# A change to a kernel

A Trainium2 kernel in raw Bass. Each change is traced through the code before it is run; then its result is given, and at the end why.

## The inputs

From the reference program:

~~~python
D_MODEL = 2048
BATCH = 1
SEQ = 256
DEPTH = 1
DIFF_HEADS = 8
DIFF_D = 64
NSA_HEADS = 8
NSA_KV = 2
NSA_GROUP = NSA_HEADS // NSA_KV
NSA_DK = 128
NSA_DV = 128
CMP_LEN = 32
CMP_STRIDE = 16
CMP_HIDDEN = 256
SLC_LEN = 64
SLC_TOPK = 16
WINDOW = 512
N_BUCKETS = 32
MAX_DISTANCE = 128
D_FF = 5632
CONV_W = 3
Q_BLOCK = 128
EPS = 1e-6
NEG = -1e30
FORCE = 1e30
TINY = 1e-30
DIFF_QK = DIFF_HEADS * 2 * DIFF_D
DIFF_V = DIFF_HEADS * 2 * DIFF_D
NSA_Q = NSA_HEADS * NSA_DK
NSA_K = NSA_KV * NSA_DK
NSA_V = NSA_KV * NSA_DV
N_GATES = NSA_HEADS * 3
SPLIT_SIZES = (DIFF_QK, DIFF_QK, DIFF_V, NSA_Q, NSA_K, NSA_V, NSA_K, NSA_V, NSA_K, NSA_V, N_GATES)
IN_COLS = 2 * DIFF_QK + DIFF_V + NSA_Q + 3 * (NSA_K + NSA_V) + N_GATES
MIX_WIDTH = DIFF_HEADS * 2 * DIFF_D + NSA_HEADS * NSA_DV
ATTN_WIDTH = D_MODEL // 2
HEAD_DIM = 64
N_Q_HEADS = ATTN_WIDTH // HEAD_DIM
N_KV_HEADS = 2
GROUP = N_Q_HEADS // N_KV_HEADS
KV_WIDTH = N_KV_HEADS * HEAD_DIM
WINDOW_2 = 128
BLOCK = 128
def setup_inputs(seed=0):
    out = dict(first_inputs(seed))
    for name, value in second_inputs(seed + 1).items():
        if name != "x":
            out[name + "_2"] = value
    return out
def setup_inputs(seed=0):
    import zlib
    import numpy as np
    out = dict(_drawn_inputs(seed))
    spreads = {}
    factors = {'lambda_q2': 8.0,
     'cmp_pos_k': 8.0,
     'conv_b': 5.884,
     'rnn_lb_logits_2': 8.0,
     'rnn_norm_gain_2': 3.908}
    for name, (base, spread) in spreads.items():
        noise = np.random.default_rng([zlib.crc32(name.encode()), seed]).standard_normal(out[name].shape)
        drawn = base * np.exp(spread * noise) if base else spread * noise
        out[name] = __import__('jax').numpy.asarray(drawn.astype(out[name].dtype))
    for name, factor in factors.items():
        out[name] = (out[name] * factor).astype(out[name].dtype)
    return out
~~~

## The kernel

This version passes the check below. Parts that the changes do not touch are left out, as marked.

~~~python
import math
import numpy as np
import concourse.bass as bass
from concourse import mybir
from contextlib import ExitStack
F32 = mybir.dt.float32
F32R = mybir.dt.float32r
ALU = mybir.AluOpType
ACT = mybir.ActivationFunctionType
AX = mybir.AxisListType
P = 128
D = 2048
S = 256
TT = S // P
# ... lines 15 to 18 left out
HD = 8
HN = 8
NKV = 2
GATES = HN * 3
NB_BUCKETS = 32
CMP_LEN, CMP_STRIDE, HID = 32, 16, 256
NC = (S - CMP_LEN) // CMP_STRIDE + 1
LAM_INIT = 0.8 - 0.6 * math.exp(0.0)
C_DQ, C_DK, C_DV, C_NQ = 0, 1024, 2048, 3072
C_KC, C_VC, C_KS, C_VS, C_KW, C_VW, C_G = 4096, 4352, 4608, 4864, 5120, 5376, 5632
# ... lines 29 to 32 left out
C_QA, C_KA, C_VA, C_QR, C_FR, C_IR, C_GR = 0, 1024, 1152, 1280, 2304, 3328, 4352
# ... lines 34 to 36 left out
STAGES = 8
SPLITS = 4
AHEAD = 3
TILE = 1024
NW = 512
TC = TILE // NW
FW = 256
FC = TILE // FW
FT = 2 * KC // FC
class Gemm:
    def __init__(self, kind, first, blocks, tiles, acc=0, turned=0):
        self.kind, self.first, self.blocks, self.tiles, self.acc = kind, first, blocks, tiles, acc
        self.turned = turned
def plan():
# ... lines 51 to 55 left out
    for name, kind, blocks, tiles in order:
        out[name] = Gemm(kind, n, blocks, tiles, up if kind == "feat" else acc, int(name in ("up1b", "down1b", "up2b", "down2b")))
        assert n % STAGES == 0
        n += blocks * tiles
        if kind == "tok":
            acc += blocks
        if kind == "feat":
            up += blocks
# ... lines 64 to 69 left out
def shape_constants():
    i = np.arange(P)
    c = {}
    c["ident"] = np.eye(P, dtype=np.float32)
    c["flip"] = np.eye(P, dtype=np.float32)[::-1].copy()
    onehot = np.zeros((NB_BUCKETS, SK), np.float32)
    for m in range(S):
        onehot[buckets(S - 1 - m), m] = 1.0
    c["onehot"] = onehot
    far = np.full((P, SK), 1e34, np.float32)
    for q in range(P):
        for lo, hi, off in ((0, 128, 0), (128, 256, 256), (256, 384, 256)):
            for col in range(lo, hi):
                d = off + q - col if lo != 0 else q - col
                if 0 <= d < P:
                    far[q, col] = d
    c["far"] = far
    ends = np.zeros((P, TT, NC), np.float32)
    for t in range(TT):
# ... lines 89 to 94 stand in the diff
    u, t = i[:, None], i[None, :]
    for n, ln in enumerate(LEVELS):
        mid = t // (2 * ln) * (2 * ln) + ln
        sums[:, n, :] = np.where(t >= mid, (u >= mid) & (u <= t), (u > t) & (u < mid))
        same = u // (2 * ln) == t // (2 * ln)
        keep[:, n, :] = same & (u % (2 * ln) < ln) & (t % (2 * ln) >= ln)
    sums[:, 7, :] = u > t
    sums[:, 8, :] = u <= t
    keep[:, 7, :] = u == t
    c["sums"] = sums
    c["keep"] = keep
    return c
def layout(a):
    return a
def build(nc, w, out, scratch):
# ... lines 110 to 112 left out
    def ev(name):
        if name not in sems:
            sems[name] = ctx.enter_context(nc.semaphore(name))
        return sems[name]
    with ctx:
        def sb(name, shape, dt=F32, on=ctx):
            return on.enter_context(nc.sbuf_tensor(name, shape, dt))
        stage = sb("stage", [P, STAGES, TILE])
        whi = sb("whi", [P, SPLITS, TILE], F32R)
        wlo = sb("wlo", [P, SPLITS, TILE], F32R)
        x = sb("x", [P, TT, D])
        ident = sb("ident", [P, P])
        grow = sb("grow", [P, D])
        cols = sb("cols", [P, 96])
        posT = sb("posT", [P, 2, CMP_LEN])
        convT = sb("convT", [P, 4, 2 * F1 // P])
        small = sb("small", [P, 24])
        hstat = sb("hstat", [P, 3, 16])
        lbs = sb("lbs", [P, 48])
        half = sb("half", [P, 1])
        parts = sb("parts", [P, TT, 8])
        stat = sb("stat", [P, 2, 16])
        here = ExitStack()
        actT = sb("actT", [P, KC, 2 * S], F32R, here)
        here.close()
        mixer1 = ExitStack()
        QT = sb("QT", [P, 32, S], F32, mixer1)
        proj = sb("proj", [P, TT, IN1], F32, mixer1)
# ... lines 141 to 146 stand in the diff
        probsT = work[:, 6 * SK:8 * SK].rearrange("p (a k) -> p a k", a=2)
        flat = proj[:, :, :].rearrange("p t n -> p (t n)")
        hankel = grow[:, :].rearrange("p (h j) -> p h j", h=8)
        vecs = flat[:, 8192:8192 + 6 * P].rearrange("p (r j) -> p r j", r=6)
        lamv = work[:, 0:256].rearrange("p (a c) -> p a c", a=4)
        tab = work[0:NB_BUCKETS, 512:528]
# ... lines 153 to 162 stand in the diff
        cst = proj[:, 0, C_DK + 384:C_DK + 384 + 3 * HN * TT].rearrange("p (a h t) -> p a h t", a=3, h=HN)
        pcT = probs[0:NC, :, 0:P]
        mixer2 = ExitStack()
        QT2 = sb("QT2", [P, 32, S], F32, mixer2)
        proj2 = sb("proj2", [P, TT, IN2], F32, mixer2)
        far = sb("far", [P, SK], F32, mixer2)
        scores2 = sb("scores2", [P, 2, SK], F32, mixer2)
        probsT2 = sb("probsT2", [P, 2, SK], F32, mixer2)
        sinks = sb("sinks", [P, 2, HA], F32, mixer2)
        sums = sb("sums", [P, 9, P], F32, mixer2)
        keep = sb("keep", [P, 8, P], F32, mixer2)
        logf = sb("logf", [P, TT, HR, P], F32, mixer2)
        fackf = sb("fackf", [P, 2, 8, P], F32, mixer2)
        kcross = sb("kcross", [P, P], F32, mixer2)
        attT = sb("attT", [P, 2, P], F32, mixer2)
        crossT = sb("crossT", [P, P], F32, mixer2)
        mixer2.close()
        kdup = QT2[:, 10:12, :].rearrange("p t (v u d) -> p t v u d", v=NKV, u=2)
# ... lines 181 to 188 left out
        sb("actT_place", [P, KC, 2 * S], F32R, ffn)
        yacc = sb("yacc", [P, TT, D], F32, ffn)
        both = ExitStack()
        gT1 = sb("gT1", [P, 24, 2 * S], F32R, both)
        pre = sb("pre", [P, 4, S + 2], F32, both)
        both.close()
        gT2 = sb("gT2", [P, 32, 2 * S], F32R, ffn)
        ffn.close()
        diag = yacc[:, 0, 0:TT * P].rearrange("p (t q) -> p t q", t=TT)
        lowsum = grow[:, 0:4 * S].rearrange("p (a s) -> p a s", a=4)
        post = grow[:, 4 * S:8 * S].rearrange("p (a s) -> p a s", a=4)
        PS = ctx.enter_context(nc.psum_tensor("PS", [P, 8, 512], F32))
# ... lines 201 to 205 left out
        GAIN = {"n1": 0, "n2": 16, "n3": 32, "n4": 48, "attn": 64, "subln": 72, "rnn": 73, "one": 74}
        C_LB = 76
        def gain_of(turn, c):
            if turn == "mix1":
                at = GAIN["subln"] if c < HD else GAIN["one"]
            elif turn == "mix2":
                at = GAIN["attn"] + c if c < 8 else GAIN["rnn"]
            else:
                at = GAIN[turn] + c
            return cols[:, at:at + 1]
        def src_of(turn, t, c):
            if turn == "mix1":
                at = C_DQ + c * P if c < HD else C_NQ + (c - HD) * P
                return proj[:, t, at:at + P]
            if turn == "mix2":
                at = C_QA + c * P if c < 8 else C_IR + (c - 8) * P
                return proj2[:, t, at:at + P]
# ... lines 223 to 235 left out
        def tok_order(eng, name, tile, take, before, defer, extra, ahead):
# ... lines 237 to 253 left out
            for b in range(2 * pairs, g.blocks):
# ... lines 255 to 257 left out
            if defer:
                return lambda: take(None, g.blocks - 1)
            if ahead is not None:
                ahead()
            if take is not None:
                take(None, g.blocks - 1)
# ... lines 264 to 269 left out
        def turn_at(name, i, s):
            g = G[name]
            k = (g.first + s) // STAGES + 1
            return 16 * k if i is None else i * (2 * g.tiles // STAGES * 16) + 16 * k
        block = ctx.enter_context(nc.Block())
        @block.sync
        def _(sp):
            def tile_in(slot, n, src, dst):
                sp.wait_ge(ev("lo_done"), n + 1)
                sp.dma_start(dst, src).then_inc(ev(f"landed{slot}"), 16)
            def tok_block(name, i, b, base):
                m, k0 = WT[name]
                col, _, _, wd = place(name, i, b)
                for j in range(G[name].tiles):
                    k = k0 + TC * j
                    slot = (b * G[name].tiles + j) % STAGES
                    tile_in(slot, base + j, m[k * P:(k + TC) * P, span(col, wd)].rearrange("(c p) n -> p c n", p=P),
                            stage[:, slot, 0:TC * wd].rearrange("p (c n) -> p c n", c=TC))
            def tok(name):
# ... lines 289 to 293 left out
                for b in range(2 * PAIRS[name], g.blocks):
                    tok_block(name, None, b, g.first + b * g.tiles)
            def feat(name):
                m, c0, other, step = UP[name]
                with sp.Fori(0, G[name].blocks) as i:
                    for j in range(FT):
                        q, kh = j // (FT // 2), j % (FT // 2)
                        src = m[kh * FC * P:(kh + 1) * FC * P, bass.ds(i * step + (c0 + q * other), FW)]
                        tile_in(j, i * FT + (G[name].first + j), src.rearrange("(c p) n -> p c n", p=P),
                                stage[:, j, :].rearrange("p (c n) -> p c n", c=FC))
            tok("in1")
            for j in range(G["cmp"].tiles):
                m = (w["cmp_k_w1"], w["cmp_v_w1"])[j // 8][0]
                r = (j % 8) * FC * P
                tile_in(j % STAGES, G["cmp"].first + j, m[r:r + FC * P, :].rearrange("(c p) n -> p c n", p=P),
                        stage[:, j % STAGES, :].rearrange("p (c n) -> p c n", c=FC))
# ... lines 310 to 318 left out
            feat("up2b")
            tok("down2b")
            for k in range(2 * TT):
                sp.wait_ge(ev("resid"), 3 * 2 * TT + k + 1)
                t, half_ = k // 2, slice((k % 2) * 1024, (k % 2 + 1) * 1024)
                sp.dma_start(out[0, t * P:(t + 1) * P, half_], x[:, t, half_]).then_inc(ev("stored"), 16)
            sp.wait_ge(ev("stored"), 16 * 2 * TT)
        @block.gpsimd
        def _(pool):
            pool.dma_start(tab, w["rel_bias"]).then_inc(ev("tab_in"), 16)
            pool.dma_start(hot, w["onehot"]).then_inc(ev("tab_in"), 16)
            pool.dma_start(flip, w["flip"]).then_inc(ev("flip_in"), 16)
            pool.dma_start(vecs[74:90, 0, :], w["rnn_lb_logits_2"].rearrange("l (r f) -> (l r) f", f=P)).then_inc(ev("more_vecs_in"), 16)
            pool.dma_start(vecs[0:CMP_LEN, 1, :], w["cmp_pos_k"][0]).then_inc(ev("more_vecs_in"), 16)
            pool.dma_start(vecs[CMP_LEN:2 * CMP_LEN, 1, :], w["cmp_pos_v"][0]).then_inc(ev("more_vecs_in"), 16)
# ... lines 334 to 339 stand in the diff
            pool.wait_ge(ev("urow"), 2)
            pool.dma_start(scratch, urow).then_inc(ev("scratch_out"), 16)
            pool.wait_ge(ev("scratch_out"), 16)
            def hankel_rows(k):
                pool.dma_start(hankel, bass.AP(scratch.tensor, 8 * k * SK, [[1, P], [SK, 8], [1, S]])).then_inc(ev("hankel_in"), 16)
            hankel_rows(0)
            pool.wait_ge(ev("half_set"), 1)
            def inv_sqrt(n, dst, src, k):
                pool.wait_ge(ev("var"), n)
                pool.tensor_tensor(dst, src, half[:, 0:1].broadcast_to((P, k)), ALU.pow).then_inc(ev("rstd"), 1)
            inv_sqrt(1, small[:, 4:6], small[:, 2:4], 2)
            pool.wait_ge(ev("bias_mm"), 4)
            hankel_rows(1)
            pool.wait_ge(ev("qt_a"), 1)
            pool.wait_ge(ev("qt_d"), 1)
# ... lines 355 to 366 stand in the diff
            pool.dma_start(keepc[:, 1, :, :], w["cmp_drop"]).then_inc(ev("keep_in"), 16)
            pool.wait_ge(ev("tile_used"), used(G["cmp"].first + G["cmp"].tiles))
            pool.dma_start(grow[:, :], w["post_mix_norm"][0:1, :].broadcast_to((P, D))).then_inc(ev("grow_in"), 16)
            inv_sqrt(2, hstat[:, 2, :], hstat[:, 1, :], 16)
            inv_sqrt(3, small[:, 4:6], small[:, 2:4], 2)
            inv_sqrt(4, small[:, 4:6], small[:, 2:4], 2)
            pool.wait_ge(ev("g_lo"), 1 + 22)
            pool.dma_start(grow[:, :], w["post_ffn_norm"][0:1, :].broadcast_to((P, D))).then_inc(ev("grow_in"), 16)
            inv_sqrt(5, small[:, 4:6], small[:, 2:4], 2)
            pool.wait_ge(ev("resid"), 4 * TT)
            pool.dma_start(grow[:, :], w["mix_post_gain_2"][0:1, :].broadcast_to((P, D))).then_inc(ev("grow_in"), 16)
            pool.dma_start(far[:, :], w["far"]).then_inc(ev("mix2_in"), 16)
            pool.dma_start(sinks[:, 0, :], w["attn_sinks_2"][0:1, :].broadcast_to((P, HA))).then_inc(ev("mix2_in"), 16)
            pool.dma_start(sums[:, :, :], w["sums"]).then_inc(ev("mix2_in"), 16)
            pool.dma_start(keep[:, :, :], w["keep"]).then_inc(ev("mix2_in"), 16)
# ... lines 382 to 400 left out
            pool.dma_start(grow[:, :], w["mlp_post_gain_2"][0:1, :].broadcast_to((P, D))).then_inc(ev("grow_in"), 16)
# ... lines 402 to 409 left out
        def _(act):
            squares = [PS[:, 4 * t:4 * t + 4, :].rearrange("p b n -> p (b n)") for t in range(TT)]
            def first_tiles(name):
                n = G[name].first
                for j in range(AHEAD):
                    act.wait_ge(ev("tile_used"), used(n + j - SPLITS + 1))
                    act.wait_ge(ev(f"landed{j}"), 16 * (n // STAGES + 1))
                    nc.scalar.activation(whi[:, j, :], stage[:, j, :], ACT.Copy).then_inc(ev("hi_done"), 1)
            def tok(name, dst, before=None, defer=False, then_first=None):
                g = G[name]
                junk = PS[:, 4 * (1 - g.turned):4 * (1 - g.turned) + 4, :]
                def tile(i, b, j, n):
                    s = b * g.tiles + j
                    wd = TC * (width(name, b) if i is None else NW)
                    act.wait_ge(ev("tile_used"), used(n - SPLITS + 1))
                    act.wait_ge(ev(f"landed{s % STAGES}"), turn_at(name, i, s))
                    nc.scalar.activation(whi[:, s % SPLITS, 0:wd], stage[:, s % STAGES, 0:wd], ACT.Copy)\
                        .then_inc(ev("hi_done"), 1)
                def take(i, b):
# ... lines 429 to 432 left out
                        act.wait_ge(ev("tile_used"), used((nb + 1) * g.tiles + g.first))
                    act.wait_ge(ev("begun"), 1)
                    if name in NORMED:
                        for t in range(TT):
                            src = yacc[:, t, span(col, wd)] if dst == "squares of sums" else PS[:, 2 * bank + t, 0:wd]
                            last = nc.scalar.activation(junk[:, 2 * bank + t, :], src, ACT.Square, accum_out=parts[:, t, span(nb, 1)])
                        last.then_inc(ev("part"), 1)
                        return
                    for t in range(TT):
                        last = nc.scalar.activation(dst[:, t, span(col, wd)], PS[:, 4 * g.turned + 2 * bank + t, 0:wd], ACT.Copy)
# ... lines 443 to 447 left out
                if name not in NORMED:
                    act.wait_ge(ev("acc_free"), 2 + g.acc + g.blocks)
# ... lines 450 to 457 left out
            def split_turned(turn):
                for c in range(KC):
                    act.wait_ge(ev("turned_" + turn), c // 2 + 1)
                    nc.scalar.activation(actT[:, c, 0:S], PS[:, c // 2, (c % 2) * S:(c % 2 + 1) * S], ACT.Copy,
                                         scale=gain_of(turn, c)).then_inc(ev("acthi_" + turn), 1)
            def feat(name, conv, before=None):
                g = G[name]
                gT = gT1 if conv else gT2
                def tiles(i, js):
                    for j in js:
                        act.wait_ge(ev("tile_used"), used(i * FT + (g.first + j - SPLITS + 1)))
                        act.wait_ge(ev(f"landed{j}"), i * 16 + (g.first // STAGES + 1) * 16)
                        nc.scalar.activation(whi[:, j % SPLITS, :], stage[:, j, :], ACT.Copy).then_inc(ev("hi_done"), 1)
                def low_sums(i, s):
                    act.wait_ge(ev("tile_used"), used(i * FT + (g.first + FT)))
                    nc.scalar.activation(lowsum, PS[:, 4 * (s ^ g.turned):4 * (s ^ g.turned) + 4, S:2 * S], ACT.Copy).then_inc(ev("low_out"), 1)
# ... lines 474 to 482 left out
                def high_parts(i):
                    if conv:
                        act.wait_ge(ev("conv_done"), i + (g.acc + 1))
                        nc.scalar.activation(lowsum[:, 0:2, :], post[:, 0:2, :], ACT.Gelu_apprx_tanh).then_inc(ev("gelu"), 1)
# ... lines 487 to 489 left out
                    nc.scalar.activation(gT[:, span(i * k, k), 0:S], post[:, 0:k, :], ACT.Copy).then_inc(ev("g_hi"), 1)
# ... lines 491 to 504 left out
                with act.Fori(1, g.blocks // 2) as r:
                    one(r * 2, 0, r * 2 - 1)
                    one(r * 2 + 1, 1, r * 2)
                def tail():
                    low_sums(g.blocks - 1, 1)
                    if conv:
                        first_tap(g.blocks - 1)
                    high_parts(g.blocks - 1)
# ... lines 513 to 522 left out
            act.wait_ge(ev("x_in"), 32)
            squares_of_x(0)
            split_turned("n1")
            act.wait_ge(ev("lam_dot"), 1)
            nc.scalar.activation(small[:, 10:12], small[:, 8:10], ACT.Exp)
            nc.scalar.activation(lbs[:, 16:32], lbs[:, 0:16], ACT.Exp).then_inc(ev("early_exp"), 1)
            tok("in1", proj)
            for m in range(0, 16, 2):
                n = TURN1[m]
                act.wait_ge(ev("qt_mm"), m + 1)
                root = 64 ** -0.5 if n < 4 else P ** -0.5 if 8 <= n < 12 else 1.0
                nc.scalar.activation(QT[:, 2 * n:2 * n + 2, :].rearrange("p c s -> p (c s)"), PS[:, m % 8, :], ACT.Copy,
                                     scale=root).then_inc(ev("qt_a"), 1)
            nc.scalar.activation(gates[:, :, :], proj[:, :, C_G:C_G + GATES], ACT.Sigmoid).then_inc(ev("gates_done"), 1)
            def compress(s):
# ... lines 538 to 544 stand in the diff
                compress(s)
                if s < NBR:
                    act.wait_ge(ev("max1"), s + 1)
                    for m in range(2 if s < HD else 1):
                        for q, (lo, hi) in enumerate(((0, P), (P, SK))):
                            last = nc.scalar.activation(scores[:, s % 2, m, lo:hi], scores[:, s % 2, m, lo:hi], ACT.Exp,
                                                        bias=stat[:, s % 2, 2 * m + q:2 * m + q + 1],
                                                        accum_out=stat[:, s % 2, 4 + 2 * m + q:5 + 2 * m + q])
                    last.then_inc(ev("exp1"), 1)
                if s >= 2:
                    act.wait_ge(ev("pt_mm1"), s - 1)
                    if s >= 4:
                        act.wait_ge(ev("pv_mm1"), s - 3)
                    last = nc.scalar.activation(probsT[:, s % 2, :], PS[:, bank_of(4, s - 2), 0:SK], ACT.Copy)
                    if s - 2 >= HD:
                        last = nc.scalar.activation(pcT[:, s % 2, :], PS[0:NC, bank_of(4, s - 2), SK:SK + P], ACT.Copy)
# ... lines 561 to 566 left out
            for n in range(HD * TT):
                h, t = n // TT, n % TT
                last = nc.scalar.activation(work[:, n * P:(n + 1) * P], proj[:, t, C_DQ + h * P:C_DQ + (h + 1) * P], ACT.Square,
# ... lines 570 to 582 left out
            for m, n in enumerate(TURN2):
                if m % 2 == 0:
                    act.wait_ge(ev("qt2_mm"), m + 1)
                    nc.scalar.activation(QT2[:, 2 * n:2 * n + 2, :].rearrange("p c s -> p (c s)"), PS[:, m % 8, :], ACT.Copy,
# ... lines 587 to 594 left out
            for n in range(4):
                act.wait_ge(ev("logf_mm"), n + 1)
                nc.scalar.activation(logf[:, n // 2, 4 * (n % 2):4 * (n % 2) + 4, :].rearrange("p a b -> p (a b)"),
                                     PS[:, n, :], ACT.Copy).then_inc(ev("logf_out"), 1)
# ... lines 599 to 606 left out
            def window_turned(s):
                if 2 <= s < HA + 2:
# ... lines 609 to 611 left out
                    nc.scalar.activation(probsT2[:, s % 2, :], PS[:, 7, 0:SK], ACT.Copy).then_inc(ev("pt_out2"), 1)
            def cross_out(h):
# ... lines 614 to 616 left out
                nc.scalar.activation(crossT[:, :], PS[:, 4, 0:P], ACT.Copy).then_inc(ev("cross_out"), 1)
            def o_out(n):
                h, t = n // TT, n % TT
                act.wait_ge(ev("o_mm"), n + 1)
                nc.scalar.activation(proj2[:, t, C_FR + h * P:C_FR + (h + 1) * P], PS[:, 5, 0:P], ACT.Copy)
# ... lines 622 to 657 left out
        def _(dve):
            def first_tiles(name):
                n = G[name].first
                for j in range(AHEAD):
                    dve.wait_ge(ev("hi_done"), n + j + 1)
                    nc.vector.tensor_tensor(wlo[:, j, :], stage[:, j, :], whi[:, j, :].bitcast(F32), ALU.subtract)\
                        .then_inc(ev("lo_done"), 1)
            def tok(name, add, before=None, extra=None, then_first=None):
                g = G[name]
                def tile(i, b, j, n):
                    s = b * g.tiles + j
                    wd = TC * (width(name, b) if i is None else NW)
                    dve.wait_ge(ev("hi_done"), n + 1)
                    nc.vector.tensor_tensor(wlo[:, s % SPLITS, 0:wd], stage[:, s % STAGES, 0:wd],
                                            whi[:, s % SPLITS, 0:wd].bitcast(F32), ALU.subtract).then_inc(ev("lo_done"), 1)
                def take(i, b):
                    col, nb, bank, wd = place(name, i, b)
                    if add:
                        dve.wait_ge(ev("tile_used"), used((nb + 1) * g.tiles + g.first))
                        for t in range(TT):
                            last = nc.vector.tensor_tensor(yacc[:, t, span(col, wd)], PS[:, 4 * g.turned + 2 * bank + t, 0:wd],
                                                           yacc[:, t, span(col, wd)], ALU.add)
                        last.then_inc(ev("acc_free"), 1)
                    dve.wait_ge(ev("grow_in"), 16 * (NORMED[name] + 1))
                    dve.wait_ge(ev("part"), nb + (4 * NORMED[name] + 1))
                    for t in range(TT):
                        src = yacc[:, t, span(col, wd)] if add else PS[:, 2 * bank + t, 0:wd]
                        last = nc.vector.tensor_tensor(yacc[:, t, span(col, wd)], src, grow[:, span(col, wd)], ALU.mult)
                    if not add:
# ... lines 687 to 689 left out
            def feat(name, conv, before=None):
                g = G[name]
                gT = gT1 if conv else gT2
                def tiles(i, js):
                    for j in js:
                        dve.wait_ge(ev("hi_done"), i * FT + (g.first + j + 1))
                        nc.vector.tensor_tensor(wlo[:, j % SPLITS, :], stage[:, j, :], whi[:, j % SPLITS, :].bitcast(F32),
                                                ALU.subtract).then_inc(ev("lo_done"), 1)
                def join(i, s):
                    dve.wait_ge(ev("low_out"), i + (g.acc + 1))
                    to = pre[:, :, 2:2 + S] if conv else lowsum
                    nc.vector.tensor_tensor(to, PS[:, 4 * (s ^ g.turned):4 * (s ^ g.turned) + 4, 0:S], lowsum, ALU.add).then_inc(ev("pre_done"), 1)
                def taps(i):
                    for tap, name_ in ((1, "tap_mid"), (0, "conv_done")):
# ... lines 704 to 707 left out
                        for a in range(4):
                            f = i * 2 + (2 * (g.acc if name == "up1b" else 0) + a % 2 + F1 // P * (a // 2))
                            last = nc.vector.scalar_tensor_tensor(post[:, a, :], pre[:, a, tap:tap + S],
                                                                  convT[:, tap, span(f, 1)], post[:, a, :],
                                                                  ALU.mult, ALU.add)
# ... lines 713 to 742 left out
                with dve.Fori(1, g.blocks // 2) as r:
                    one(r * 2, 0, r * 2 - 1)
                    one(r * 2 + 1, 1, r * 2)
                def tail():
                    join(g.blocks - 1, 1)
                    if conv:
                        taps(g.blocks - 1)
                    product(g.blocks - 1)
                    low_parts(g.blocks - 1)
                return tail
            def mean_square(k, src, dst, count, ready, n):
                dve.wait_ge(ev(ready), n)
                nc.vector.tensor_scalar(dst, src, 1.0 / count, EPS, ALU.mult, ALU.add).then_inc(ev("var"), 1)
            def root_of_x(k, n):
                dve.wait_ge(ev("ssq"), k)
                me(nc.vector.tensor_reduce(small[:, 0:2], parts[:, :, 4:6], AX.X, ALU.add))
                nc.vector.tensor_scalar(small[:, 2:4], small[:, 0:2], 1.0 / D, EPS, ALU.mult, ALU.add).then_inc(ev("var"), 1)
# ... lines 760 to 769 left out
            def residual(name, n):
                dve.wait_ge(ev("part"), 4 * NORMED[name] + 4)
                me(nc.vector.tensor_reduce(small[:, 0:2], parts[:, :, 0:4], AX.X, ALU.add))
                nc.vector.tensor_scalar(small[:, 2:4], small[:, 0:2], 1.0 / D, EPS, ALU.mult, ALU.add).then_inc(ev("var"), 1)
                dve.wait_ge(ev("rstd"), n)
                for k in range(2 * TT):
                    t, half_ = k // 2, slice((k % 2) * 1024, (k % 2 + 1) * 1024)
                    nc.vector.scalar_tensor_tensor(x[:, t, half_], yacc[:, t, half_], small[:, 4 + t:5 + t], x[:, t, half_],
                                                   ALU.mult, ALU.add).then_inc(ev("resid"), 1)
# ... lines 779 to 782 left out
            dve.sem_inc(ev("lo_done"), STAGES)
# ... lines 784 to 801 left out
            nc.vector.tensor_reduce(small[:, 8:10], lamv[:, 0:2, :], AX.X, ALU.add).then_inc(ev("lam_dot"), 1)
# ... lines 803 to 809 left out
            me(nc.vector.tensor_tensor(lbs[:, 32:40], lbs[:, 16:24], lbs[:, 24:32], ALU.add))
            me(nc.vector.reciprocal(lbs[:, 32:40], lbs[:, 32:40]))
            me(nc.vector.tensor_tensor(lbs[:, 32:40], lbs[:, 16:24], lbs[:, 32:40], ALU.mult))
            me(nc.vector.tensor_scalar(lbs[:, 40:48], lbs[:, 32:40], -1.0, 1.0, ALU.mult, ALU.add))
            def bias_rows(b):
                if b < G["in1"].blocks - 2:
                    return
                for n in range(4 * (b - G["in1"].blocks + 2), 4 * (b - G["in1"].blocks + 3)):
# ... lines 818 to 822 left out
            for m in range(1, 16, 2):
                n = TURN1[m]
                dve.wait_ge(ev("qt_mm"), m + 1)
                root = 64 ** -0.5 if n < 4 else P ** -0.5 if 8 <= n < 12 else 1.0
                nc.vector.tensor_scalar(QT[:, 2 * n:2 * n + 2, :].rearrange("p c s -> p (c s)"), PS[:, m % 8, :], root, None,
                                        ALU.mult).then_inc(ev("qt_d"), 1)
            flat_h = cst.rearrange("p a h t -> p a (h t)")
            flat_p = pcs.rearrange("p h t c -> p (h t) c")
            def wide(k):
                return flat_h[:, k, :].rearrange("p (n o) -> p n o", o=1).broadcast_to((P, HN * TT, NC))
            def masked(src, k, op):
                for t in range(TT):
                    mask = keepc[:, k, t, :].rearrange("p (o c) -> p o c", o=1).broadcast_to((P, HN, NC))
                    last = nc.vector.tensor_tensor(pcs[:, :, t, :], src[:, :, t, :], mask, op)
                me(last)
# ... lines 838 to 844 stand in the diff
                    dve.wait_ge(ev("keep_in"), 32)
                    dve.wait_ge(ev("cmp_mm"), 1)
                    masked(PS[:, 7, 0:256].rearrange("p (h t c) -> p h t c", h=HN, t=TT)[:, :, :, 0:NC], 0, ALU.mult)
                    masked(pcs, 1, ALU.add)
                    me(nc.vector.tensor_reduce(flat_h[:, 0, :], flat_p, AX.X, ALU.max))
                    nc.vector.tensor_tensor(flat_p, flat_p, wide(0), ALU.subtract).then_inc(ev("cmp_shift"), 1)
            def compressed_probs(s):
                if s == 10:
                    dve.wait_ge(ev("cmp_exp"), 1)
                    dve.wait_ge(ev("gates_done"), 1)
                    masked(pcs, 0, ALU.mult)
                    me(nc.vector.tensor_reduce(flat_h[:, 1, :], flat_p, AX.X, ALU.add))
                    me(nc.vector.tensor_scalar(flat_h[:, 1, :], flat_h[:, 1, :], TINY, None, ALU.max))
                    me(nc.vector.reciprocal(flat_h[:, 1, :], flat_h[:, 1, :]))
                    gate0 = gates[:, :, :].rearrange("p t (h b) -> p h t b", b=3)[:, :, :, 0]
                    me(nc.vector.tensor_tensor(cst[:, 2, :, :], cst[:, 1, :, :], gate0, ALU.mult))
                    nc.vector.tensor_tensor(flat_p, flat_p, wide(2), ALU.mult).then_inc(ev("cmp_probs"), 1)
            def front(s):
# ... lines 863 to 868 left out
                me(nc.vector.tensor_tensor(scores[:, s % 2, 0:maps, :], PS[:, 2 * (s % 2):2 * (s % 2) + maps, 0:SK], b, ALU.add))
# ... lines 870 to 873 left out
            def weigh(s):
# ... lines 875 to 878 left out
                if s < HD:
# ... lines 880 to 886 left out
                    for q, (lo, hi) in enumerate(((0, P), (P, SK))):
                        last = nc.vector.scalar_tensor_tensor(probs[:, s % 2, lo:hi], scores[:, s % 2, 1, lo:hi],
                                                              st[:, 10 + q:11 + q], probs[:, s % 2, lo:hi],
                                                              ALU.mult, ALU.add)
# ... lines 891 to 895 left out
            def take_out(s):
                dve.wait_ge(ev("pv_mm1"), s + 1)
                o = PS[:, bank_of(5, s), 0:3 * P].rearrange("p (t d) -> p t d", t=3)
                if s < HD:
                    nc.vector.tensor_copy(proj[:, :, C_DQ + s * P:C_DQ + (s + 1) * P], o[:, 0:TT, :]).then_inc(ev("o_out1"), 1)
                    return
                h, mine = (s - HD) // 2, (s - HD) % 2
                at = [proj[:, t, C_NQ + h * P:C_NQ + (h + 1) * P] for t in range(TT)]
                wt = weights[:, s % 4, :]
                ln["dve"] += 1
                if mine == 0:
                    nc.vector.tensor_copy(at[0], o[:, 2, :]).then_inc(ev("self_dve"), 1)
                    nc.vector.tensor_scalar(at[1], o[:, 1, :], wt[:, 1:2], None, ALU.mult)
                else:
                    nc.vector.tensor_tensor(at[1], o[:, 2, :], at[1], ALU.add).then_inc(ev("self_dve"), 1)
                    nc.vector.scalar_tensor_tensor(at[0], o[:, 0, :], wt[:, 0:1], at[0], ALU.mult, ALU.add)
                dve.wait_ge(ev("self_dve"), ln["dve"])
                nc.vector.scalar_tensor_tensor(at[mine], o[:, mine, :], wt[:, mine:mine + 1], at[mine], ALU.mult, ALU.add)\
# ... lines 914 to 930 left out
            for t in range(TT):
                o = proj[:, t, C_DQ:C_DQ + HD * P].rearrange("p (h d) -> p h d", h=HD)
# ... lines 933 to 948 left out
            dve.wait_ge(ev("acc_free"), 2 + G["in2"].acc + G["in2"].blocks)
            for v in range(NKV):
                src = proj2[:, :, C_KA + v * 64:C_KA + (v + 1) * 64]
                for u in range(2):
                    last = nc.vector.tensor_copy(kdup[:, :, v, u, :], src)
# ... lines 954 to 962 left out
            for h in range(HR):
                f = QT2[:, 24 + h, :]
                nc.vector.tensor_scalar(f, f, lbs[:, 40 + h:41 + h], lbs[:, 32 + h:33 + h], ALU.mult, ALU.add)
# ... lines 966 to 969 left out
            nc.vector.tensor_scalar(QT2[:, 24:32, :], QT2[:, 24:32, :], -1.0, 1.0, ALU.mult, ALU.add).then_inc(ev("key_done"), 1)
            dve.wait_ge(ev("mix2_in"), 64)
            me(nc.vector.tensor_scalar(sinks[:, 1, :], sinks[:, 0, :], -1.0, None, ALU.mult))
            def front2(s):
# ... lines 974 to 977 left out
                me(nc.vector.scalar_tensor_tensor(scores2[:, s % 2, :], far[:, :], slope, PS[:, 6, 0:SK], ALU.mult, ALU.add))
# ... lines 979 to 982 left out
            def weigh2(s):
                dve.wait_ge(ev("exp2"), s + 1)
                st = stat[:, s % 2, :]
                me(nc.vector.tensor_tensor(st[:, 4:6], st[:, 4:6], st[:, 6:8], ALU.add))
# ... lines 987 to 995 left out
            for n in range(NR + 2):
# ... lines 997 to 1003 left out
                if 1 <= n <= NR:
# ... lines 1005 to 1008 left out
                    nc.vector.tensor_reduce(attT[:, (n - 1) % 2, :], attm.rearrange("p l t -> p t l"), AX.X, ALU.add).then_inc(ev("att_out"), 1)
# ... lines 1010 to 1042 left out
        def _(pe):
            def tok(name, lhs, up=None, turned=None, extra=None):
                g, pairs = G[name], PAIRS[name]
                T = g.tiles
                def one(i, b, base):
                    _, nb, bank, wd = place(name, i, b)
                    pe.wait_ge(ev("acc_free"), nb + (g.acc + 1))
                    for j in range(T):
                        if turned is not None and b == 0:
                            pe.wait_ge(ev("actlo_" + turned), max(4, TC * (j + 1)))
                        if up is not None and b == 0 and j == T - (2 if up.startswith("up2") else 1):
                            pe.wait_ge(ev("g_lo"), 1 + G[up].acc + G[up].blocks)
                        s = (b * T + j) % SPLITS
                        pe.wait_ge(ev("lo_done"), base + (j + 1 + STAGES))
# ... lines 1057 to 1065 left out
                        last.then_inc(ev("tile_used"), 1)
                if up is not None:
                    pe.wait_ge(ev("pre_done"), 1 + G[up].acc + G[up].blocks)
                    pe.wait_ge(ev("g_lo"), G[up].acc + G[up].blocks)
# ... lines 1070 to 1073 left out
                for b in range(2 * pairs, g.blocks):
# ... lines 1075 to 1077 left out
            def feat(name, down=None, turned=None):
                g = G[name]
                with pe.Fori(0, g.blocks // 2) as r:
                    for s in range(2):
                        i = r * 2 + s
                        pe.wait_ge(ev("pre_done"), i + (g.acc + 1))
                        if s == 1 and down is not None:
                            pe.wait_ge(ev("acc_free"), 2 + G[down].acc + G[down].blocks)
                        for j in range(FT):
                            if turned is not None and s == 0:
                                pe.wait_ge(ev("actlo_" + turned), min(FC * (j + 1), KC))
                            pe.wait_ge(ev("lo_done"), i * FT + (g.first + j + 1 + STAGES))
                            for c in range(FC):
                                k = j % (FT // 2) * FC + c
                                for f in range(2):
                                    o = PS[:, 4 * (s ^ g.turned) + 2 * (j // (FT // 2)) + f, :]
                                    at = slice(c * FW + f * P, c * FW + (f + 1) * P)
                                    nc.tensor.matmul(o, whi[:, j % SPLITS, at], actT[:, k, :], start=k == 0, stop=False)
                                    last = nc.tensor.matmul(o[:, S:2 * S], wlo[:, j % SPLITS, at], actT[:, k, 0:S],
                                                            start=False, stop=k == KC - 1)
                            last.then_inc(ev("tile_used"), 1)
            def turn(name, ready, n):
                pe.wait_ge(ev(ready), n)
                for c in range(KC):
                    for t in range(TT):
                        at = (c % 2) * S + t * P
                        if ready == "diag":
                            last = nc.tensor.matmul(PS[:, c // 2, at:at + P], src_of(name, t, c), diag[:, t, :], start=True, stop=True)
                        else:
                            last = nc.tensor.transpose(PS[:, c // 2, at:at + P], src_of(name, t, c), ident[:, :])
                    if c % 2:
                        last.then_inc(ev("turned_" + name), 1)
            pe.sem_inc(ev("tile_used"), SPLITS)
# ... lines 1111 to 1121 left out
            def bias_rows(b):
                k = b - G["in1"].blocks + 2
# ... lines 1124 to 1132 left out
            turn("n1", "diag", 2)
            tok("in1", actT, turned="n1", extra=bias_rows)
            pe.wait_ge(ev("acc_free"), 2 + G["in1"].blocks)
            pe.wait_ge(ev("bias_done"), 8)
            COLS = ([C_DQ + c * P for c in range(8)] + [C_DK + c * P for c in range(8)] + [C_NQ + c * P for c in range(8)]
                    + [c0 + g * P for c0 in (C_KC, C_VC, C_KS, C_KW) for g in range(NKV)])
            for m, n in enumerate(TURN1):
                if m >= 8:
                    pe.wait_ge(ev("qt_d" if m % 2 else "qt_a"), (m - 8) // 2 + 1)
                for c in range(2):
                    for t in range(TT):
                        at = COLS[2 * n + c]
                        last = nc.tensor.transpose(PS[:, m % 8, c * S + t * P:c * S + (t + 1) * P],
                                                   proj[:, t, at:at + P], ident[:, :])
# ... lines 1147 to 1152 stand in the diff
                    pe.wait_ge(ev("tile_used"), used(g.first + 2 * s))
# ... lines 1154 to 1180 stand in the diff
                    pe.wait_ge(ev("kc_out"), 1)
                    for n in range(HN * TT):
# ... lines 1183 to 1189 stand in the diff
            def branch(s):
                if s < HD:
                    return [(QT[64 * m:64 * m + 64, s, :], QT[64 * m:64 * m + 64, 8 + s, :]) for m in range(2)], C_DV + s * P
                h, kind = (s - HD) // 2, (s - HD) % 2
                g = h // (HN // NKV)
                return [(QT[:, 16 + h, :], QT[:, 28 + 2 * kind + g, :])], (C_VS, C_VW)[kind] + g * P
            for s in range(NBR + 3):
                if s < NBR:
                    if s >= 2:
                        pe.wait_ge(ev("max1"), s - 1)
                    for m, (q, k) in enumerate(branch(s)[0]):
                        nc.tensor.matmul(PS[:, 2 * (s % 2) + m, 0:P], q[:, 0:P], k[:, 0:P], start=True, stop=True)
                        last = nc.tensor.matmul(PS[:, 2 * (s % 2) + m, P:SK], q[:, P:S], k[:, 0:S], start=True, stop=True)
                    last.then_inc(ev("log_mm1"), 1)
                compress(s)
                if 2 <= s < NBR + 2:
# ... lines 1206 to 1209 left out
                    src = probs[:, r % 2, :] if r < HD else scores[:, r % 2, 0, :]
                    for b in range(3):
                        last = nc.tensor.transpose(PS[:, bank_of(4, r), b * P:(b + 1) * P], src[:, b * P:(b + 1) * P], ident[:, :])
                    if r >= HD:
                        last = nc.tensor.transpose(PS[0:NC, bank_of(4, r), SK:SK + P], pcs[:, (r - HD) // 2, (r - HD) % 2, :], ident[:, :])
                    last.then_inc(ev("pt_mm1"), 1)
                if s >= 3:
# ... lines 1217 to 1224 left out
                    nc.tensor.matmul(o[:, 0:P], pt[:, 0:P], proj[:, 0, v:v + P], start=True, stop=True)
                    nc.tensor.matmul(o[:, P:2 * P], pt[:, P:2 * P], proj[:, 0, v:v + P], start=True, stop=False)
                    nc.tensor.matmul(o[:, P:2 * P], pt[:, 2 * P:3 * P], proj[:, 1, v:v + P], start=False, stop=True)\
# ... lines 1228 to 1231 left out
            pe.wait_ge(ev("acc_free"), 2 + G["out1"].acc + G["out1"].blocks)
# ... lines 1233 to 1239 left out
            pe.wait_ge(ev("acc_free"), 2 + G["in2"].acc + G["in2"].blocks)
            pe.wait_ge(ev("kdup"), 1)
            for m, n in enumerate(TURN2):
                if m >= 8:
                    pe.wait_ge(ev("qt2_d" if m % 2 else "qt2_a"), (m - 8) // 2 + 1)
                for c in range(2):
                    for t in range(TT):
                        if n == 4:
                            src = kdup[:, t, c, :, :].rearrange("p u d -> p (u d)")
                        else:
                            at = C_QA + (2 * n + c) * P if n < 4 else C_QR + (2 * n + c - 16) * P
                            src = proj2[:, t, at:at + P]
                        last = nc.tensor.transpose(PS[:, m % 8, c * S + t * P:c * S + (t + 1) * P], src, ident[:, :])
# ... lines 1253 to 1263 left out
            def window_scores(s):
# ... lines 1265 to 1267 left out
                q, k = QT2[rows, s // 2, :], QT2[rows, 8 + s // (HA // NKV), :]
# ... lines 1269 to 1277 left out
            def window_values(r):
                pe.wait_ge(ev("pt_out2"), r + 1)
                v = C_VA + r // (HA // NKV) * 64
# ... lines 1281 to 1340 left out
            pe.wait_ge(ev("acc_free"), 2 + G["out2"].acc + G["out2"].blocks)
# ... lines 1342 to 1351 left out
def kernel(**inputs):
# ... lines 1353 to 1356 left out
    for name in _INS:
        a = np.ascontiguousarray(inputs[name])
# ... lines 1359 to 1368 left out
~~~

## The check

Each version is built for the chip and then run in the instruction-level simulator with its race detector on. The run must end, and the outputs must be finite and agree with the reference within bounds. A version can fail by a data race, a semaphore race, a deadlock, NaN or inf, wrong values, a read of memory that it has not written, or a refusal by the build. The simulator fills memory that was never written with NaN and refuses most reads of bytes that still belong to an earlier tile. The race detector takes semaphore waits and drains, with what follows from them, as order. Queue order serves between TensorE's matmuls and transposes, except in the row-tile case below; on another engine it does not order a compute instruction's write after an earlier compute instruction's read, whatever the distance. It also counts as data races, when nothing orders them, two engines on one PSUM bank and 32-partition quadrant, reads included; two matmuls from different row tiles of one tiling mode into one bank and quadrant; and two Pool instructions in which different Q7 cores both read or both write the same 16 partitions, the cores being counted from each operand's start partition. A wait on an engine's compute instruction covers its earlier compute instructions. Most reads of SBUF or PSUM bytes last written under another tensor's name are refused, padding included.

## Change 1, to the kernel above

~~~diff
--- before.py
+++ after.py
@@ -89,6 +89,7 @@
         for n in range(NC):
             ends[:, t, n] = (n * CMP_STRIDE + CMP_LEN - 1 <= t * P + i)
     c["cmp_keep"] = ends
+    c["stack"] = np.tile(np.eye(32, dtype=np.float32), (4, 1))
     c["cmp_drop"] = ((1.0 - ends) * NEG).astype(np.float32)
     sums = np.zeros((P, 9, P), np.float32)
     keep = np.zeros((P, 8, P), np.float32)
@@ -141,6 +142,8 @@
         bias = sb("bias", [P, 16, SK], F32, mixer1)
         work = sb("work", [P, 3072], F32, mixer1)
         gates = sb("gates", [P, TT, GATES], F32, mixer1)
+        part = sb("part", [P, 2, HID], F32, mixer1)
+        stack = sb("stack", [P, 32], F32, mixer1)
         mixer1.close()
         scores = work[:, 0:4 * SK].rearrange("p (a m k) -> p a m k", a=2, m=2)
         probs = work[:, 4 * SK:6 * SK].rearrange("p (a k) -> p a k", a=2)
@@ -153,10 +156,10 @@
         hot = work[0:NB_BUCKETS, 1024:1024 + SK]
         flip = work[:, 1536:1664]
         urow = work[0:16, 2048:2048 + SK]
-        blocks = grow[:, 0:2 * CMP_LEN * NKV * NC].rearrange("p (v l g c) -> p v l g c", v=2, l=CMP_LEN, g=NKV)
+        blocks = grow[:, :].rearrange("p (v l g c) -> p v l g c", v=2, l=CMP_LEN, g=NKV)
         w2 = proj[:, 0, C_KC:C_KC + 512].rearrange("p (v a n) -> p v a n", v=2, a=2)
-        hid = proj[:, 1, C_KC:C_KC + 4 * 2 * NC].rearrange("p (v a c) -> p v a c", v=2, a=2)
-        kcT = proj[:, 1, C_KC + 128:C_KC + 128 + 2 * NC]
+        hid = proj[:, 1, C_KC:C_KC + 4 * 32].rearrange("p (v a c) -> p v a c", v=2, a=2)
+        kcT = proj[:, 1, C_KC + 128:C_KC + 128 + 32]
         vc = proj[0:NC, 1, C_KC + 192:C_KC + 192 + NKV * P].rearrange("p (g d) -> p g d", g=NKV)
         pcs = proj[:, 0, C_DK:C_DK + HN * TT * NC].rearrange("p (h t c) -> p h t c", h=HN, t=TT)
         keepc = proj[:, 0, C_DK + 256:C_DK + 256 + 2 * TT * NC].rearrange("p (a t c) -> p a t c", a=2, t=TT)
@@ -334,6 +337,7 @@
             for j in range(3):
                 pool.dma_start(vecs[0:88, 2 + j, :], w["conv_w"][0, j].rearrange("(r f) -> r f", f=P)).then_inc(ev("more_vecs_in"), 16)
             pool.dma_start(vecs[0:88, 5, :], w["conv_b"][0].rearrange("(r f) -> r f", f=P)).then_inc(ev("more_vecs_in"), 16)
+            pool.dma_start(stack[:, :], w["stack"]).then_inc(ev("stack_in"), 16)
             for j, nm in enumerate(("lambda_q1", "lambda_q2", "lambda_k1", "lambda_k2")):
                 pool.dma_start(lamv[:, j, :], w[nm][0:1, :].broadcast_to((P, 64))).then_inc(ev("lam_in"), 16)
             pool.memset(half[:, :], -0.5).then_inc(ev("half_set"), 1)
@@ -355,12 +359,13 @@
             for j, nm in enumerate(("cmp_k_w2", "cmp_v_w2")):
                 pool.dma_start(w2[:, j, :, :], w[nm][0].rearrange("(a p) n -> p a n", p=P)).then_inc(ev("w2_in"), 16)
             pool.wait_ge(ev("cols"), 1)
+            pool.memset(blocks[:, :, :, :, NC:NC + 1].rearrange("p v l g c -> p (v l g) c"), 0.0).then_inc(ev("blocks_done"), 1)
             for v in range(2):
                 for g in range(NKV):
                     for a in range(2):
                         src = QT[:, 24 + 2 * v + g, 16 * a:16 * a + 16 * NC].rearrange("p (c b) -> p b c", b=16)
                         add = posT[:, v, 16 * a:16 * a + 16].rearrange("p (b o) -> p b o", o=1).broadcast_to((P, 16, NC))
-                        pool.tensor_tensor(blocks[:, v, 16 * a:16 * a + 16, g, :], src, add, ALU.add).then_inc(ev("blocks_done"), 1)
+                        pool.tensor_tensor(blocks[:, v, 16 * a:16 * a + 16, g, 0:NC], src, add, ALU.add).then_inc(ev("blocks_done"), 1)
             pool.wait_ge(ev("qt_a"), 8)
             pool.wait_ge(ev("qt_d"), 8)
             pool.dma_start(keepc[:, 0, :, :], w["cmp_keep"]).then_inc(ev("keep_in"), 16)
@@ -538,7 +543,12 @@
                 if s in (4, 8):
                     v = s // 4 - 1
                     act.wait_ge(ev("tile_used"), used(G["cmp"].first + STAGES * (v + 1)))
-                    nc.scalar.activation(hid[:, v, :, :], PS[:, 6:8, 0:2 * NC], ACT.Gelu_apprx_tanh).then_inc(ev("hid_done"), 1)
+                    nc.scalar.activation(part[:, v, :], PS[:, 6, v * HID:(v + 1) * HID], ACT.Copy).then_inc(ev("part_out"), 1)
+                if s in (5, 8):
+                    v = (s - 4) // 4 if s == 8 else 0
+                    act.wait_ge(ev("hidden_mm"), v + 1)
+                    nc.scalar.activation(hid[:, v, :, :], PS[:, 7, v * 64:(v + 1) * 64].rearrange("p (a c) -> p a c", a=2),
+                                         ACT.Gelu_apprx_tanh).then_inc(ev("hid_done"), 1)
                 if s == 8:
                     act.sem_inc(ev("hi_done"), G["cmp"].tiles)
             for s in range(NBR + 2):
@@ -838,7 +848,7 @@
             def compressed(s):
                 if s == 9:
                     dve.wait_ge(ev("kc_mm"), 1)
-                    nc.vector.tensor_copy(kcT, PS[:, 7, 0:2 * NC])
+                    nc.vector.tensor_copy(kcT, PS[:, 7, 0:32])
                     nc.vector.tensor_copy(vc, PS[0:NC, 7, 2 * P:4 * P].rearrange("p (g d) -> p g d", g=NKV)).then_inc(ev("kc_out"), 1)
             def compressed_scores(s):
                 if s == 9:
@@ -1147,6 +1157,12 @@
                 last.then_inc(ev("qt_mm"), 1)
             pe.wait_ge(ev("qt_a"), 8)
             pe.wait_ge(ev("qt_d"), 8)
+            def hidden(v):
+                pe.wait_ge(ev("part_out"), v + 1)
+                for a in range(2):
+                    last = nc.tensor.matmul(PS[:, 7, v * 64 + a * 32:v * 64 + (a + 1) * 32], part[:, v, a * P:(a + 1) * P], stack[:, :],
+                                            start=True, stop=True)
+                last.then_inc(ev("hidden_mm"), 1)
             def compress(s):
                 g = G["cmp"]
                 if 1 <= s <= g.tiles // 2:
@@ -1154,27 +1170,28 @@
                     pe.sem_inc(ev("lo_done"), 2)
                 if s < g.tiles // 2:
                     v = s // 4
-                    pe.wait_ge(ev("blocks_done"), 4 * (v + 1))
-                    if v:
-                        pe.wait_ge(ev("hid_done"), 1)
+                    pe.wait_ge(ev("blocks_done"), 4 * (v + 1) + 1)
                     for j in (2 * s, 2 * s + 1):
                         pe.wait_ge(ev(f"landed{j % STAGES}"), 16 * ((g.first + j) // STAGES + 1))
                         for l in range(FC):
                             k = FC * (j % STAGES) + l
-                            for a in range(2):
-                                at = stage[:, j % STAGES, l * HID + a * P:l * HID + (a + 1) * P]
-                                last = nc.tensor.matmul(PS[:, 6 + a, 0:2 * NC], at,
-                                                        blocks[:, v, k, :, :].rearrange("p g c -> p (g c)"),
-                                                        start=k == 0, stop=k == CMP_LEN - 1)
+                            last = nc.tensor.matmul(PS[32 * l:32 * l + 32, 6, v * HID:(v + 1) * HID],
+                                                    blocks[:, v, k, :, :].rearrange("p g c -> p (g c)"),
+                                                    stage[:, j % STAGES, l * HID:(l + 1) * HID],
+                                                    start=j % STAGES == 0, stop=j % STAGES == STAGES - 1)
                         last.then_inc(ev("tile_used"), 1)
+                if s == 5:
+                    pe.wait_ge(ev("stack_in"), 16)
+                    hidden(0)
                 if s == 8:
+                    hidden(1)
                     pe.wait_ge(ev("w2_in"), 32)
                     pe.wait_ge(ev("hid_done"), 2)
                     for a in range(2):
-                        nc.tensor.matmul(PS[:, 7, 0:2 * NC], w2[:, 0, a, :], hid[:, 0, a, :], start=a == 0, stop=a == 1)
+                        nc.tensor.matmul(PS[:, 7, 0:32], w2[:, 0, a, :], hid[:, 0, a, :], start=a == 0, stop=a == 1)
                     for g in range(NKV):
                         for a in range(2):
-                            last = nc.tensor.matmul(PS[0:NC, 7, (2 + g) * P:(3 + g) * P], hid[:, 1, a, g * NC:(g + 1) * NC],
+                            last = nc.tensor.matmul(PS[0:NC, 7, (2 + g) * P:(3 + g) * P], hid[:, 1, a, g * 16:g * 16 + NC],
                                                     w2[:, 1, a, :], start=a == 0, stop=a == 1)
                     last.then_inc(ev("kc_mm"), 1)
                 if s == 9:
@@ -1183,7 +1200,7 @@
                         h, t = n // TT, n % TT
                         g = h // (HN // NKV)
                         last = nc.tensor.matmul(PS[:, 7, n * 16:n * 16 + NC], QT[:, 16 + h, t * P:(t + 1) * P],
-                                                kcT[:, g * NC:(g + 1) * NC], start=True, stop=True)
+                                                kcT[:, g * 16:g * 16 + NC], start=True, stop=True)
                     last.then_inc(ev("cmp_mm"), 1)
                 if s == 10:
                     pe.wait_ge(ev("cmp_probs"), 1)
~~~

### Trace

1. Hunks in order.
- Constant `stack`, 128×32, four stacked identities.
- New SBUF tensors `part` [P,2,256] and `stack` [P,32] in `mixer1`.
- `blocks` covers all of `grow`, with c = 2048/(2·32·2) = 16. `hid` becomes [2,2,32] and `kcT` 32 wide.
- Pool: DMA of `stack` on new semaphore `stack_in`.
- Pool: memset of column 15 of `blocks`, +1 on `blocks_done`. The adds write `0:NC`.
- ScalarE `compress`: copy from bank 6 to `part` (`part_out`) at s=4, 8. Gelu from bank 7 to `hid` after `hidden_mm` at s=5, 8.
- VectorE: the `kcT` copy is 32 wide.
- TensorE: new `hidden(v)` into bank 7.
- TensorE `compress`: operands swapped, output in bank 6, `blocks_done` target +1, the `hid_done` wait at v=1 removed, `hidden` called at s=5, 8, stride 16.
- `cmp_mm`: `kcT` stride 16.

2. Shapes. NC = 224//16+1 = 15. The tile loads use `j // 8` over two matrices, so cmp has 16 tiles, s runs 0..7, and v = s//4. `whi`-sized tiles give FC = 1024/256 = 4, so k = 4·(j%8)+l runs 0..31. `hid` ends at C_KC+128, `kcT` at C_KC+160, and `vc` starts at C_KC+192. These do not overlap.

3. New compress matmul. The stationary operand `blocks[:, v, k]` is [128,32] and the moving operand is [128,256]. The output is 32 partitions starting at 0, 32, 64 or 96, with 256 columns of bank 6. The Trainium skill, "TensorE: Matmul & The Clock Gate", allows column tiles at those starts. All four use the same row tile, so queue order holds among them.
Start flags: j=0 starts each quadrant once and j=1..7 accumulate. At j=8 `start` clears the bits of bank 6 per quadrant. The v=0 data in columns 0:256 stays, and its group is already complete. Accumulation is sound.

4. Values. part[32l+m, n] is the partial sum over k ≡ l mod 4. `hidden` forms out[n, m] = Σ_p part[p, a·128+n]·stack[p, m], the sum of the four partials, transposed. That matches the old `hid` layout with m = g·16+c. Pad columns 15 and 31 are zero through the memset, so Gelu gives 0, and the readers of `hid[:, 1]` and of `kcT` take `g*16:g*16+NC`. The arithmetic agrees.

5. Memset and `blocks_done`. The memset writes c=15 only and the adds write c<15, so the bytes are disjoint. Each instruction starts at partition 0, so each core keeps its own partitions. Nine increments meet targets 5 and 9. `grow` is also `hankel`. The second `hankel_rows` DMA and its readers had to finish before the old adds as well, and the memset stands behind the same waits `qt_a`≥1 and `qt_d`≥1. TensorE issues those transposes after `bias_done`≥8. The memset adds no exposure past that chain.

6. Space and aliasing of `stack`. Growth is 2 KiB + 128 B per partition, and the total cannot be formed from the printed lines. `stack` lies after QT (32 KiB), proj (2·5656·4 B, about 44 KiB), bias, work, gates and part. `actT` takes 16·512·4 = 32 KiB at the same base, so `stack` is far above it. `yacc` and `diag` start at 32 KiB and end by 48 KiB. The early DMA therefore hits no live tensor. TensorE waits `stack_in`≥16 before the first read.

7. Bank 6 at the boundary v=0 to v=1. The ScalarE copy at s=4 waits `tile_used` for tile first+8, that is TensorE's j=7, and then reads `PS[:, 6, 0:256]` on all four quadrants.
TensorE at s=4 runs these waits: `max1`≥3 before the scores, `tile_used` for its own tiles, `blocks_done`≥9 and `landed0`/`landed1`. It then writes `PS[32l:32l+32, 6, 256:512]`.
The old code had `pe.wait_ge(ev("hid_done"), 1)` at this point, which ordered the ScalarE read of banks 6:8 before the v=1 writes. That wait is removed. `part_out` is first waited for in `hidden(0)`, at s=5, after the matmuls of both s=4 and s=5.

8. Does another chain order the copy before those writes?
- `max1`≥3 at s=4 is VectorE's `front(2)`. At most it follows `exp1` of step 0 or 1. ScalarE's `compress(4)` comes after its exp of step 3, so this wait does not cover the copy.
- At s=5, `max1`≥4 is `front(3)`. The `scores[:, s % 2]` buffer of step 3 was last used at step 1, which is again before the copy.
- TensorE's transposes and value matmuls before `compress(4)` belong to r ≤ 1. Their waits are left out. They concern ScalarE steps up to 3: `probsT` for r is copied at step r+2, and TensorE step 3 consumes r=0 from ScalarE step 2.
- `landed0` for tile 8 follows `lo_done`, which TensorE itself increments in `compress` after its own `tile_used` wait. ScalarE takes no part in it.
In the other direction, the copy waits only for tile 7, so it is not ordered after the writes of tiles 8 and 9.
The columns are disjoint (0:256 against 256:512). The Trainium skill, "PSUM — Partial Sum Buffer", states that two engines on one bank and quadrant collide even at disjoint columns, and the check counts that as a data race. ScalarE's read and TensorE's writes share bank 6 on all quadrants with no order between them. The removed wait leaves a PSUM bank conflict.

9. Bank 7. `hidden(0)` at s=5 writes columns 0:64. Gelu(0) waits `hidden_mm`≥1. `hidden(1)` at s=8 waits `part_out`≥2, the ScalarE copy at s=8, which covers the earlier Gelu(0). Gelu(1) waits `hidden_mm`≥2. The `kc_mm` matmuls wait `hid_done`≥2 before writing bank 7. These accesses are ordered. The values of `bank_of` are left out.

10. Deadlock check. ScalarE `compress(5)` needs TensorE `hidden(0)`, which needs `part_out`≥1 from ScalarE s=4, and `max1`≥4 from `front(3)`. All of these come before ScalarE step 5. TensorE step 4 needs nothing from ScalarE step 5. At s=8, `part_out`≥2 needs tile 15 from TensorE s=7. `hidden(1)` follows it, then Gelu(1), then `hid_done`≥2. TensorE step 7 needs ScalarE only up to about step 6. No cycle appears.

11. Weighing. The operands are legal by the tile-position rule, the values agree, and no wait cycle forms. The fault that remains is the unordered pair on bank 6: the ScalarE copy into `part[:, 0]` against TensorE's matmuls for tiles 8 to 11. It lacks an ordering edge on every schedule. A refusal for space or for the 32-column float32 tiles cannot be shown from the printed lines. The forecast is a data race by PSUM bank conflict.

Verdict before the run: it fails with a data race (chance of passing: 7 in 100).

### Result

The version failed with a data race.

~~~text
PsumBankConflict: PSUM bank conflict (core 0): Activation READ(PS) and the earlier PE WRITE(PS) both use PSUM bank 6, partitions 0-31, and nothing orders them: the earlier instruction is PE instruction #1329 and engine Activation is only synchronized with PE instructions through #1317.
Prior Instruction I-9020 :  PE Matmult wait:S[landed1]>=224 out=[dt.float32@PS_set+3328:[[4096, 32], [1, 256]]] in=[dt.float32@stage_set+1024:[[8192, 128], [1, 256]], dt.float32@grow_set+1152:[[2048, 128], [1, 32]]] start_tensor_calc=False stop_tensor_calc=False tile_size=(128, 32) tile_position=(0, 0) 
Current Instruction I-2293 : ACT Activation wait:S[tile_used]>=108 out=[dt.float32@part_set:[[512, 128], [1, 256]]] in=[dt.float32@PS_set+3072:[[4096, 128], [1, 256]], 0, 1, 0] func=ActivationFunctionType.Copy  update:S[part_out]++1
~~~

## Trying a fix

Step 8 found it. PE #1329 writes at PS_set+3328, bank 6 column 256, for tile 9 (`landed1`). ScalarE's copy reads from +3072 and waits only `tile_used`>=108, hence PE through #1317. TensorE needs `part_out`>=1 where the `hid_done` wait stood.

~~~diff
--- before.py
+++ after.py
@@ -1172,4 +1172,6 @@
                     v = s // 4
                     pe.wait_ge(ev("blocks_done"), 4 * (v + 1) + 1)
+                    if v:
+                        pe.wait_ge(ev("part_out"), 1)
                     for j in (2 * s, 2 * s + 1):
                         pe.wait_ge(ev(f"landed{j % STAGES}"), 16 * ((g.first + j) // STAGES + 1))
~~~

The wait puts the copy of columns 0:256 before tiles 8 to 15. The copy needs tile 7 and ScalarE step 3, both fed by TensorE through step 3, so no cycle forms. The second `part_out` increment follows tile 15, hence this wait. The second copy is covered by `hidden(1)`. Bank 7 and the padded columns look sound; the left-out `bank_of` and the still unrun later steps are the remaining risk. Chance of passing: 90 in 100.

The patched version passed the check.

The pass confirms that `part_out`>=1 before the v=1 matmuls supplies the missing order; the patched version was not run on a chip. The try gives the wrong source for #1317. The printed lines put 14 TensorE matmuls and transposes between the last matmul of tile 7 and #1329, so `tile_used`>=108 reaches at most #1314. The count fits the last transpose of r=1, which ScalarE awaits at its step 3 through `pt_mm1`>=2; that too comes before tile 8. It cures the fault and adds no more order than one shared bank needs. It gives up the overlap of ScalarE's first copy with tiles 8 to 11, and the rest of the change stays. The wait repeats for s=5 to 7; standing at s=4 alone, it would serve as well.

## Why change 1 failed

The deciding rule is in the check and in the Trainium skill, "PSUM — Partial Sum Buffer": two engines on one bank and quadrant collide even at disjoint columns. Before the change, `pe.wait_ge(ev("hid_done"), 1)` held the v=1 matmuls behind ScalarE's read of `PS[:, 6:8, 0:2 * NC]`. A run on the chip would be harmed whenever the two overlap, since that page reports an error status and mostly wrong data for the colliding reader.

The trace in hindsight. Steps 7 and 8 decided it and hold: the removed `hid_done` wait, and the bank rule at disjoint columns.

Step 8 rested on left-out waits for the transposes, the value matmuls and `front`. The first run shows that they do not order this pair. Step 6 assumed the left-out `KC` and `IN1`, and step 9 could not see `bank_of`.

The first run reached the simulator, which settles the doubts on space and on the 32-column tiles for the build. The patched version then bears out the values of step 4, the bank 7 order of step 9 and the absence of a wait cycle in step 10, with one wait added. The trace named no second fault, and none showed.

To carry over. When a change packs two accumulation groups into different columns of one PSUM bank and removes a TensorE wait, check that the read-out of the first group is ordered before TensorE's writes of the second, or after them. Disjoint columns in one bank and quadrant do not separate two engines.
